# A change to a kernel

A Trainium2 kernel in raw Bass. Each change is traced through the code before it is run; then its result is given, and at the end why.

## The inputs

From the reference program:

~~~python
D_MODEL = 1024
BATCH = 1
SEQ = 2048
DEPTH = 1
DEC_BATCH = 1
DEC_SEQ = 32
PAST_LEN = 512
CHUNK = 64
MIX_WIDTH = D_MODEL
POOL_WIDTH = MIX_WIDTH // 2
POOL_WINDOWS = (2, 4, 8, 16)
POOL_GROUPS = len(POOL_WINDOWS)
POOL_GROUP_WIDTH = POOL_WIDTH // POOL_GROUPS
POOL_HIST = max(POOL_WINDOWS) - 1
SB_WIDTH = MIX_WIDTH - POOL_WIDTH
SB_HEAD_DIM = 64
SB_HEADS = SB_WIDTH // SB_HEAD_DIM
SB_SCALE = 1.0 / math.sqrt(SB_HEAD_DIM)
QBLOCK = 128
D_FF = int(math.ceil(8 * D_MODEL / 3 / 256)) * 256
DEEPNORM_ALPHA = (2 * DEPTH) ** 0.25
DEEPNORM_BETA = (8 * DEPTH) ** -0.25
LN_EPS = 1e-5
kernel_name = "pool_stickbreak_hybrid_stream_step"
_drawn_inputs = setup_inputs
def setup_inputs(seed: int = 0) -> dict:
    key = jax.random.key(seed)
    kk = jax.random.split(key, 20)
    f32 = jnp.float32
    nrm = lambda k, shape: jax.random.normal(k, shape, f32)
    v_col = jnp.concatenate([jnp.ones((POOL_WIDTH + 2 * SB_WIDTH,), f32),
                             jnp.full((SB_WIDTH,), DEEPNORM_BETA, f32)])
    return {
        "x_prompt": nrm(kk[0], (BATCH, SEQ, D_MODEL)),
        "x_sample": nrm(kk[1], (DEC_BATCH, DEC_SEQ, D_MODEL)),
        "cache_k": nrm(kk[2], (DEPTH, DEC_BATCH, PAST_LEN, SB_HEADS, SB_HEAD_DIM)),
        "cache_v": DEEPNORM_BETA * nrm(kk[3], (DEPTH, DEC_BATCH, PAST_LEN, SB_HEADS, SB_HEAD_DIM)),
        "state_pool": nrm(kk[4], (DEPTH, DEC_BATCH, POOL_HIST, POOL_WIDTH)),
        "c_prompt": nrm(kk[5], (BATCH, D_MODEL)),
        "c_sample": nrm(kk[6], (DEC_BATCH, D_MODEL)),
        "w_ada": 0.5 * D_MODEL ** -0.5 * nrm(kk[7], (DEPTH, D_MODEL, 6 * D_MODEL)),
        "b_ada": 0.02 * nrm(kk[8], (DEPTH, 6 * D_MODEL)),
        "w_in": D_MODEL ** -0.5 * nrm(kk[9], (DEPTH, D_MODEL, POOL_WIDTH + 3 * SB_WIDTH)) * v_col,
        "w_pool": POOL_GROUP_WIDTH ** -0.5 * nrm(kk[10], (DEPTH, POOL_GROUPS, POOL_GROUP_WIDTH, POOL_GROUP_WIDTH)),
        "pool_scale": 1.0 + 0.1 * nrm(kk[11], (DEPTH, POOL_WIDTH)),
        "w_o": DEEPNORM_BETA * MIX_WIDTH ** -0.5 * nrm(kk[12], (DEPTH, MIX_WIDTH, D_MODEL)),
        "ln1_g": 1.0 + 0.02 * nrm(kk[13], (DEPTH, D_MODEL)),
        "ln1_b": 0.02 * nrm(kk[14], (DEPTH, D_MODEL)),
        "w_gu": D_MODEL ** -0.5 * nrm(kk[15], (DEPTH, D_MODEL, 2 * D_FF)),
        "w_down": DEEPNORM_BETA * D_FF ** -0.5 * nrm(kk[16], (DEPTH, D_FF, D_MODEL)),
        "ln2_g": 1.0 + 0.02 * nrm(kk[17], (DEPTH, D_MODEL)),
        "ln2_b": 0.02 * nrm(kk[18], (DEPTH, D_MODEL)),
    }
def setup_inputs(seed=0):
    import zlib
    import numpy as np
    out = dict(_drawn_inputs(seed))
    spreads = {}
    factors = {'cache_k': 8.0,
     'cache_v': 7.297,
     'state_pool': 4.718,
     'pool_scale': 5.304,
     'ln1_g': 20.531,
     'ln1_b': 21.55,
     'ln2_g': 23.292,
     'ln2_b': 23.719,
     'w_gu': 3.612,
     'w_down': 3.615}
    for name, (base, spread) in spreads.items():
        noise = np.random.default_rng([zlib.crc32(name.encode()), seed]).standard_normal(out[name].shape)
        drawn = base * np.exp(spread * noise) if base else spread * noise
        out[name] = __import__('jax').numpy.asarray(drawn.astype(out[name].dtype))
    for name, factor in factors.items():
        out[name] = (out[name] * factor).astype(out[name].dtype)
    return out
~~~

## The kernel

This version passes the check below. Parts that the changes do not touch are left out, as marked.

~~~python
import concourse.bass as bass
from concourse import mybir
from contextlib import ExitStack
f32 = mybir.dt.float32
f16 = mybir.dt.float16
bf16 = mybir.dt.bfloat16
i32 = mybir.dt.int32
ALU = mybir.AluOpType
ACT = mybir.ActivationFunctionType
AX = mybir.AxisListType
RMAX = bass.bass_isa.ReduceOp.max
P = 128
D = 1024
KD = D // P
SEQ = 2048
NT = SEQ // P
TS = 32
# ... lines 18 to 21 left out
SBW = 512
HD = 64
NH = SBW // HD
# ... lines 25 to 27 left out
BLK = 512
# ... lines 29 to 31 left out
TOP = 14
# ... lines 33 to 35 left out
def encoder_step(nc, x_prompt, x_sample, cache_k, cache_v, state_pool, c_prompt, c_sample,
# ... lines 37 to 41 left out
    with ctx:
        def sb(name, shape, dt):
            return ctx.enter_context(nc.sbuf_tensor(name, shape, dt))
        def sem(name):
            return ctx.enter_context(nc.semaphore(name))
# ... lines 47 to 52 left out
        ident = sb("ident", [P, P], f32)
        ident_b = sb("ident_b", [P, P], bf16)
# ... lines 55 to 58 left out
        small = sb("small", [P, 112], f32)
        wmax = sb("wmax", [P, 40], f32)
        ones_r = sb("ones_r", [8, P], f32)
        hidden_t = sb("hidden_t", [P, NT + 1, KD, 2, P], f16)
        WORK = 33000
        work = sb("work", [P, WORK], f32)
        ps = ctx.enter_context(nc.psum_tensor("ps", [P, 8, 512], f32))
        def w32(at, n):
            assert at + n <= WORK, (at, n)
            return work[:, at:at + n]
        def w16(at, n):
            assert at + n // 2 <= WORK, (at, n)
            return work[:, at:at + n // 2].bitcast(f16)
        C_NEGHALF, C_SH, C_FH, C_SH2, C_FH2 = 0, 1, 2, 3, 4
        C_SGU, C_SWD, C_SWO, C_SMIX = 5, 6, 7, 8
        C_FGU, C_FWD, C_FWO, C_FMIX, C_SHID, C_FHID = 9, 10, 11, 12, 13, 14
        C_F1, C_F2, C_FWOMIX, C_FDOWN = 15, 16, 17, 18
        C_W = 20
        C_EPS = 19
        C_PSCALE = 24
# ... lines 79 to 81 left out
        C_TS, C_TF = 64, 72
        C_ZNOW = 61
        C_SPARE = 63
        C_Z = 80
        C_INV = 46
        def c1(i, n=1):
            return col[:, i:i + n]
        A_X = [w32(1024 * i, 1024) for i in range(6)] + [w32(22528, 1024), w32(23552, 1024)]
        A_WADA = w32(6144, 16384).rearrange("p (s k n) -> p s k n", s=8, k=KD)
        A_FULL = w32(24576, 4096).rearrange("p (q k n) -> p q k n", q=4, k=2)
        A_HISTROW = w32(28672, 512)
        A_CROW = w32(29184, 128)
        A_BROW = w32(29312, 128)
        A_CSIG = w32(29440, 16)
# ... lines 96 to 102 stand in the diff
        B_U = w32(10240, UW)
        B_S = [w32(12352, UW), w32(14464, UW)]
        B_THL = [w16(23360 + 2048 * s, 4096).rearrange("p (h t) -> p h t", h=2) for s in range(2)]
        B_VT = [w32(12352, TOK), w32(14464, TOK)]
# ... lines 107 to 112 left out
        C_Q = [w16(3072 * e, 2048) for e in range(2)]
        C_K = [w16(3072 * e + 1024, 4096).rearrange("p (h t) -> p h t", h=2) for e in range(2)]
        PRP = 2052
        C_PR = w32(6144, 4 * PRP)
# ... lines 117 to 125 stand in the diff
        C_KS = w32(23728, 128).rearrange("p (h t) -> p h t", h=4)
        C_VN = w32(23856, 512)
        C_SST = w32(24368, 128)
# ... lines 129 to 134 left out
        C_TRI = work[:, 32560:32816].bitcast(bf16)
        MOD_ROW = w32(32304, 256)
# ... lines 137 to 164 left out
        ct_mm, csig_set, ct_set = sem("ct_mm"), sem("csig_set"), sem("ct_set")
        ada_mm, ada_row, mod_turned = sem("ada_mm"), sem("ada_row"), sem("mod_turned")
# ... lines 167 to 184 left out
        vmax_set, mix_max, mix_ar, mix_set = sem("vmax_set"), sem("mix_max"), sem("mix_ar"), sem("mix_set")
        wm_in = [sem("wm_in0"), sem("wm_in1")]
        wm_done = sem("wm_done")
# ... lines 188 to 194 stand in the diff
                                                    sem("scan_set"), sem("prod_set"))
        at_mm, at_act, at_dve, av_mm = sem("at_mm"), sem("at_act"), sem("at_dve"), sem("av_mm")
        o_scaled, o_split, tri_set = sem("o_scaled"), sem("o_split"), sem("tri_set")
# ... lines 198 to 216 left out
        class Steps:
            def __init__(self, eng, sem_):
                self.eng, self.sem, self.n, self.reg, self.lo, self.per = eng, sem_, 0, None, 0, 0
            def done(self, ins):
                ins.then_inc(self.sem, 1)
                self.n += 1
# ... lines 223 to 234 left out
        def moving(k, hl, blk):
            if blk < 4:
                return hidden_t[:, 4 * blk:4 * blk + 4, k, hl, :]
            return hidden_t[:, NT, k, hl, 0:TS]
# ... lines 239 to 242 left out
        UNITS = [(b, kc) for b in range(4) for kc in range(b, -1, -1)]
        NU = len(UNITS)
        NTILE = 4 * NU * NH
        def tile_of(m):
            u, j = m // 4, m % 4
            b, kc = UNITS[u % NU]
            return u, u // NU, b, kc, j, (j + 1) * P if kc == b else BLK
# ... lines 250 to 255 stand in the diff
        ADA_AT = [NU * h + u for h in range(6) for u in (0, 3, 6)][1:17]
        FIN_TURN, FIN_SPREAD = 4 * (6 * NU + 1) + 1, 4 * (6 * NU + 3) + 1
        TOP_COL, TOP_DIAG = small[:, 16:17], small[:, 17:22]
# ... lines 259 to 289 left out
        nv_p = new_v_prompt[0, 0].rearrange("(i p) h d -> i p (h d)", p=P)
# ... lines 291 to 302 left out
        def _(sp):
# ... lines 304 to 306 left out
            def load_ada(s):
                sp.dma_start(A_WADA[:, s, :, :], w_ada_k[:, :, 256 * s:256 * (s + 1)]).then_inc(wada_in[s // 2], 16)
# ... lines 309 to 378 left out
            def load_qk(hp, e):
                r = slice(HD * e, HD * e + HD)
                for half in range(2):
                    rows = slice(HD * half, HD * half + HD)
                    sp.dma_start(C_Q[e][rows, :], q_hl_dram[hp, half, r, :]).then_inc(head_in[e], 16)
# ... lines 384 to 390 stand in the diff
                prompt, sample = (nk_p, nk_s) if c < 4 else (nv_p, nv_s)
                at = slice((c % 4) * P, (c % 4 + 1) * P)
                sp.wait_ge(kvt_out, m + 1)
# ... lines 394 to 451 left out
            def load_ada_piece(i):
                if i:
                    sp.wait_ge(z_mm, 4 * ADA_AT[i - 1] + 1)
                sp.dma_start(C_ADA, w_ada_k[:, :, 2 * D + 256 * i:2 * D + 256 * (i + 1)]).then_inc(ada_in, 16)
            w_o_k = w_o[0].rearrange("(k p) n -> k p n", p=P)
            load_ada_piece(0)
            load_pool(0)
            for h in range(NH):
                for i in range(16):
# ... lines 461 to 470 stand in the diff
                            load_ada_piece(i)
                if h % 2 == 0 and h < NH - 2:
                    load_pool(h // 2 + 1)
                if h == 6:
                    sp.wait_ge(pool_lo, 20)
# ... lines 476 to 482 stand in the diff
                        sp.dma_start(D_RAW[k], w_o_k[k]).then_inc(wo_raw, 16)
            sp.wait_ge(scan_set, NTILE)
            sp.wait_ge(prod_set, NTILE)
            sp.wait_ge(at_mm, NTILE)
# ... lines 487 to 491 left out
            sp.wait_ge(av_mm, NTILE)
# ... lines 493 to 566 left out
        def _(pool):
# ... lines 568 to 600 left out
            for c in range(1, 16):
                s = c % 2
                pool.wait_ge(w_mx, c + 1)
                all_max(small[:, 8 + s:9 + s], small[:, 6 + s:7 + s]).then_inc(w_ar, 1)
            pool.memset(c1(C_SPARE), 0.0)
            def product(m):
                u, h, b, kc, j, w = tile_of(m)
# ... lines 608 to 618 left out
            def head_split(blk, issued):
# ... lines 620 to 625 left out
                pool.wait_ge(o_scaled, blk + 1)
                own.done(pool.tensor_copy(dst[0], st))
                own.wait()
                pool.tensor_tensor(dst[1], st, dst[0], ALU.subtract).then_inc(o_split, 1)
# ... lines 630 to 638 left out
            def rstd_d(ready, done, n, s):
                pool.wait_ge(ready, n)
                rstd(D_STAT[s]).then_inc(done, 1)
            def lo_d(t, s, rows=P):
                pool.wait_ge(d_hi, t + 1)
                pool.tensor_tensor(hidden_t[:, t, :, 1, 0:rows], D_HF[s].rearrange("p (k t) -> p k t", k=KD)[:, :, 0:rows],
                                   hidden_t[:, t, :, 0, 0:rows], ALU.subtract).then_inc(d_lo, 1)
# ... lines 646 to 652 left out
            def lo_hid(grp, j, blk):
                cols, n = blk_cols(grp, blk), blk_width(grp, blk)
                pool.wait_ge(hid_hi, hid_n(grp, j, blk))
                pool.tensor_tensor(E_HID[:, j, 1, cols:cols + n], E_H[:, 0:n], E_HID[:, j, 0, cols:cols + n],
                                   ALU.subtract).then_inc(hid_lo, 1)
# ... lines 658 to 671 left out
        def _(act):
            act.wait_ge(ct_mm, 1)
            act.activation(A_CSIG, ps[:, 6, 0:16], ACT.Sigmoid).then_inc(csig_set, 1)
            def modulate(src_bank, full, t, s, vec, group, done, rows=P):
                for k in range(KD):
                    ins = act.activation(full[:, k * P:k * P + rows],
                                         ps[:, src_bank + k // 4, (k % 4) * P:(k % 4) * P + rows], ACT.Identity,
                                         scale=mod_t[:, vec + 1, k, group:group + 1],
                                         bias=mod_t[:, vec, k, group:group + 1])
                ins.then_inc(done, 1)
            def hi_part(t, full, full_done, hi_done, rows=P):
                act.wait_ge(full_done, t + 1)
                act.activation(hidden_t[:, t, :, 0, 0:rows], full.rearrange("p (k t) -> p k t", k=KD)[:, :, 0:rows],
                               ACT.Identity).then_inc(hi_done, 1)
            def full_a(g, k):
# ... lines 687 to 690 left out
                act.activation(A_FULL[:, k // 2, k % 2, :], ps[:, 4 + k % 4, :], ACT.Identity,
                               scale=mod_t[:, 1, k, 0:1], bias=mod_t[:, 0, k, 0:1]).then_inc(a_full, 1)
            def high_a(g, q):
                act.wait_ge(a_full, 8 * g + 2 * q + 2)
                act.activation(hidden_t[:, 4 * g:4 * g + 4, 2 * q:2 * q + 2, 0, :].rearrange("p i k t -> p k i t"),
                               A_FULL[:, q, :, :].rearrange("p k (i t) -> p k i t", t=P),
                               ACT.Identity).then_inc(a_hi, 1)
# ... lines 698 to 704 left out
            def sample_a():
                act.wait_ge(a_tr, 33)
                for k in range(KD):
                    ins = act.activation(A_SFULL[:, k, :], ps[:, 4, TS * k:TS * (k + 1)], ACT.Identity,
                                         scale=mod_t[:, 1, k, 1:2], bias=mod_t[:, 0, k, 1:2])
                ins.then_inc(a_full, 1)
                act.wait_ge(a_full, 33)
                act.activation(hidden_t[:, NT, :, 0, 0:TS], A_SFULL, ACT.Identity).then_inc(a_hi, 1)
            act.wait_ge(mod_set, 1)
            def w_split(c, s):
                act.wait_ge(w_s, c + 1)
                act.activation(B_HL[s][:, 0:KD * P], B_RAW[s], ACT.Identity,
                               scale=c1(C_W + 2 * s)).then_inc(w_hi, 1)
            def evac(c, s, dst, prompt_at=0, sample_at=SEQ):
                for blk in range(5):
# ... lines 720 to 722 left out
                    act.activation(dst[:, at:at + n], ps[:, blk, 0:n], ACT.Identity,
                                   scale=c1(C_W + 2 * s + 1)).then_inc(proj_out, 1)
            def wpool_evac(g):
                for blk in range(5):
# ... lines 727 to 729 left out
                    act.activation(B_S[g % 2][:, BLK * blk:BLK * blk + n], ps[:, 5 + m % 2, 0:n], ACT.Identity,
                                   scale=c1(C_PSCALE + g)).then_inc(wpool_out, 1)
# ... lines 732 to 745 left out
            def high_part(c, src):
                act.wait_ge(proj_out, 5 * c + 4)
                act.activation(B_THL[c % 2][:, 0, :], src[:, 0:SEQ], ACT.Identity,
                               scale=c1(C_TS + c - 4)).then_inc(t_hi, 1)
# ... lines 750 to 757 left out
            def evac_rows(c, s, blk):
                act.wait_ge(proj_mm, 5 * c + blk + 1)
                at, n = (BLK * blk, BLK) if blk < 4 else (SEQ, TS)
                act.activation(B_VT[s][:, at:at + n], ps[:, blk, 0:n], ACT.Identity,
                               scale=c1(C_W + 2 * s + 1)).then_inc(proj_out, 1)
            def rows_out(m):
# ... lines 764 to 767 left out
                act.activation(B_STG[m % 4][0:rows, 0:n], ps[0:rows, 5 + m % 2, 0:n], ACT.Identity).then_inc(kvt_out, 1)
# ... lines 769 to 799 left out
            def plus(m):
                u, h, b, kc, j, w = tile_of(m)
                n, z = pair_width(m), m % 4
                act.wait_ge(z_mm, m + 2)
                if u >= 3:
                    act.wait_ge(at_mm, 4 * u - 8)
# ... lines 806 to 808 left out
                act.activation(C_A[u % 3][:, j:j + 2, 0:n], ps[:, z:z + 2, 0:n], ACT.Sigmoid,
                               scale=c1(C_Z + 2 * (h // 2) + 1)).then_inc(be_set, 1)
                if j == 0 and u in ADA_AT:
# ... lines 812 to 844 stand in the diff
                    src = C_POOL[:, BLK * q:BLK * (q + 1)].rearrange("p (i t) -> p i t", t=P)
                    dst = hidden_t[:, 4 * q:4 * q + 4, g, 0, :]
                else:
                    src, dst = C_POOL[:, SEQ:TOK], hidden_t[:, NT, g, 0, 0:TS]
                act.activation(dst, src, ACT.Identity, scale=c1(C_SMIX)).then_inc(pool_hi, 1)
            def wo_high(k):
# ... lines 851 to 854 left out
                act.activation(D_WO[k][:, 0, :], D_RAW[k], ACT.Identity, scale=c1(C_SWO)).then_inc(wo_hi, 1)
# ... lines 856 to 860 left out
            blk = 0
            for m in range(NTILE + 9):
                if m % 2 == 0 and m + 2 < NTILE:
# ... lines 864 to 884 stand in the diff
                act.wait_ge(sz_mm, g + 1)
                for dst, sc in ((C_SP[g], -SCALE), (C_SA[g], SCALE)):
                    act.activation(dst[:, 0:PAST], ps[:, 6, 0:PAST], ACT.Sigmoid, scale=sc).then_inc(ssig, 1)
                    act.activation(dst[:, PAST:PAST + TS], ps[:, 7, 0:TS], ACT.Sigmoid, scale=sc).then_inc(ssig, 1)
# ... lines 889 to 894 left out
            def gu_split(n, s, used):
# ... lines 896 to 898 left out
                act.activation(E_GHL[s][:, 0, :, :, :], E_GRAW, ACT.Identity, scale=c1(C_SGU)).then_inc(gu_hi, 1)
            def hidden(grp, j, blk):
# ... lines 901 to 906 left out
                act.activation(E_SIG[:, 0:n], ps[:, 2 * blk, 0:n], ACT.Sigmoid, scale=c1(C_F1)).then_inc(sig_set, 1)
                act.wait_ge(hid_set, m)
                act.activation(E_HID[:, j, 0, cols:cols + n], E_H[:, 0:n], ACT.Identity).then_inc(hid_hi, 1)
# ... lines 910 to 914 left out
            def dn_split(g):
                act.wait_ge(wd_raw[g % 3], 16 * (g // 3 + 1))
                act.activation(E_DHL[slab_home(g)][:, 0, :], E_DRAW[g % 3], ACT.Identity,
                               scale=c1(C_SWD)).then_inc(wd_hi, 1)
                if g and g + 2 < 6 * NF and g % (2 * NF) not in (2 * NF - 2, 2 * NF - 1):
                    load_dn(g + 2)
            def gate_rows(b):
                act.wait_ge(g2_mm, b + 1)
                act.activation(E_G2[:, b, :], ps[:, 4 + 2 * b:6 + 2 * b, :].rearrange("p a n -> p (a n)"),
                               ACT.Identity).then_inc(g2_set, 1)
# ... lines 925 to 966 left out
        def _(v):
# ... lines 968 to 980 left out
            def stats(x, stat, rows, aggr):
                own.done(v.bn_stats(stat[0:rows, 0:6], x[0:rows, 0:512]))
                step(v.bn_stats(stat[0:rows, 6:12], x[0:rows, 512:1024]))
                v.memset(small[:, 64:65], 0.0)
# ... lines 985 to 988 left out
            def xhat_a(t, rows=P):
                x, stat = A_X[t % 8][0:rows, :], A_STAT[t % 8][0:rows, :]
                v.wait_ge(a_rstd, t + 1)
                v.tensor_scalar(x, x, stat[:, 12:13], stat[:, 15:16], ALU.subtract, ALU.mult).then_inc(a_xhat, 1)
            def low_a(g, q):
                v.wait_ge(a_hi, 4 * g + q + 1)
                hi, lo = [hidden_t[:, 4 * g:4 * g + 4, 2 * q:2 * q + 2, half, :].rearrange("p i k t -> p k i t")
# ... lines 996 to 1006 stand in the diff
            own.wait()
            v.memset(small[:, 64:65], 0.0).then_inc(ct_set, 1)
            def mod_scale(vec, top, s_col, f_col, bound):
                flat = [mod_t[:, vec + i, :, :].rearrange("p k b -> p (k b)") for i in range(2)]
                step(v.tensor_tensor(small[:, 4:5], top[:, 0:1], top[:, 1:2], ALU.add))
                step(v.tensor_scalar(c1(bound), small[:, 4:5], LN_ROOT, None, ALU.mult))
                pow2(c1(bound), c1(s_col), c1(f_col))
                own.done(v.tensor_scalar(flat[0], flat[0], c1(s_col), None, ALU.mult))
                return v.tensor_scalar(flat[1], flat[1], c1(s_col), None, ALU.mult)
            def mod_maxima(vec, dst):
                flat = [mod_t[:, vec + i, :, :].rearrange("p k b -> p (k b)") for i in range(2)]
                step(v.tensor_scalar(flat[1], flat[1], 1.0, None, ALU.add))
                own.done(abs_max(dst[:, 0:1], flat[0]))
# ... lines 1020 to 1026 stand in the diff
            ada_rows(0)
            stats_a(0)
            stats_a(1)
            ada_rows(1)
# ... lines 1031 to 1043 left out
            mod_maxima(0, small[:, 0:2]).then_inc(mod_max, 1)
# ... lines 1045 to 1048 left out
            mod_scale(0, small[:, 2:4], C_SH, C_FH, C_BOUND).then_inc(mod_set, 1)
            def prep_max(c):
# ... lines 1051 to 1054 left out
                abs_max(small[:, 6 + s:7 + s], B_RAW[s]).then_inc(w_mx, 1)
# ... lines 1056 to 1072 left out
            def prep_low(c):
                s = c % 2
                v.wait_ge(w_hi, c + 1)
                v.scalar_tensor_tensor(B_HL[s][:, KD * P:2 * KD * P], B_RAW[s], c1(C_W + 2 * s),
                                       B_HL[s][:, 0:KD * P], ALU.mult, ALU.subtract).then_inc(w_lo, 1)
            def pool_rows(g):
# ... lines 1079 to 1094 left out
                v.tensor_tensor(dst[:, 16:first], dst[:, 16:first], B_U[:, 16:first],
                                ALU.subtract).then_inc(pooled_set, 1)
# ... lines 1097 to 1103 left out
            def low_part(c, src):
                v.wait_ge(t_hi, c - 3)
                v.scalar_tensor_tensor(B_THL[c % 2][:, 1, :], src[:, 0:SEQ], c1(C_TS + c - 4), B_THL[c % 2][:, 0, :],
                                       ALU.mult, ALU.subtract).then_inc(t_lo, 1)
# ... lines 1108 to 1120 left out
            v.tensor_copy(small[:, 8:9], ps[:, 3, 4:5]).then_inc(w_ar, 1)
# ... lines 1122 to 1139 left out
            v.tensor_tensor(hidden_t[:, NT, :, 1, 0:TS], A_SFULL, hidden_t[:, NT, :, 0, 0:TS],
                            ALU.subtract).then_inc(a_lo, 1)
# ... lines 1142 to 1181 left out
            v.memset(small[:, 64:65], 0.0).then_inc(mix_max, 1)
            v.memset(small[:, 65:66], 0.0).then_inc(vmax_set, 1)
# ... lines 1184 to 1186 left out
            def mix_scale():
# ... lines 1188 to 1190 left out
                v.memset(small[:, 64:65], 0.0).then_inc(mix_set, 1)
            def scan(m):
                u, h, b, kc, j, w = tile_of(m)
                at = BLK * kc
# ... lines 1195 to 1199 left out
                if kc == b:
                    v.tensor_tensor_scan(row, ps[:, m % 4, w - 1::-1], C_TRI[:, 4 * P - 1:4 * P - w - 1 if j < 3 else None:-1],
                                         1.0, ALU.mult, ALU.max).then_inc(scan_set, 1)
# ... lines 1203 to 1213 stand in the diff
                                             ALU.add))
                if k == FIN_TURN:
# ... lines 1216 to 1236 stand in the diff
                    src = C_POOL[:, BLK * q:BLK * (q + 1)].rearrange("p (i t) -> p i t", t=P)
                    hi, lo = [hidden_t[:, 4 * q:4 * q + 4, g, half, :] for half in range(2)]
                else:
                    src = C_POOL[:, SEQ:TOK]
                    hi, lo = [hidden_t[:, NT, g, half, 0:TS] for half in range(2)]
                v.scalar_tensor_tensor(lo, src, c1(C_SMIX), hi, ALU.mult, ALU.subtract).then_inc(pool_lo, 1)
            def wo_low(k):
                v.wait_ge(wo_hi, k + 1)
                v.scalar_tensor_tensor(D_WO[k][:, 1, :], D_RAW[k], c1(C_SWO), D_WO[k][:, 0, :],
                                       ALU.mult, ALU.subtract).then_inc(wo_lo, 1)
            def fin_maxima():
                top = small[:, 86:91]
# ... lines 1249 to 1258 left out
            def fin_products():
# ... lines 1260 to 1263 left out
                own.done(v.tensor_tensor(c1(C_FDOWN), c1(C_FWD), c1(C_FHID), ALU.mult))
                step(v.tensor_tensor(c1(C_F1), c1(C_FGU), c1(C_FH2), ALU.mult))
                own.done(v.tensor_tensor(c1(C_F2), c1(C_F1), c1(C_SHID), ALU.mult))
# ... lines 1267 to 1270 left out
            for m in range(NTILE + 10):
                if m < NTILE:
                    scan(m)
                if m == 0:
# ... lines 1275 to 1292 stand in the diff
                    wo_low(m - NTILE + 2)
                if m == 224:
                    fin_maxima()
# ... lines 1296 to 1300 left out
            def keys_turned(hp):
                v.wait_ge(ck_mm, hp + 1)
                v.tensor_copy(C_CKT[:, hp, :], ps[:, 6 + hp % 2, :]).then_inc(ck_set, 1)
# ... lines 1304 to 1314 left out
            def sample_out():
# ... lines 1316 to 1319 left out
                v.tensor_tensor(hidden_t[:, NT, 4:8, 1, 0:TS], st, hidden_t[:, NT, 4:8, 0, 0:TS],
                                ALU.subtract).then_inc(so_split, 1)
# ... lines 1322 to 1328 left out
            def front_d(t):
# ... lines 1330 to 1336 left out
                v.scalar_tensor_tensor(D_R[s][r, :], D_X[s][r, :], ALPHA, D_R[s][r, :],
                                       ALU.mult, ALU.add).then_inc(d_res, 1)
                v.wait_ge(d_res, t + 1)
                stats(D_R[s], D_STAT[s], rows, d_aggr1)
            def xhat_d(t):
# ... lines 1342 to 1345 left out
                v.tensor_scalar(D_XH[s][r, :], D_X1[s][r, :], D_STAT[s][r, 12:13], D_STAT[s][r, 15:16],
                                ALU.subtract, ALU.mult).then_inc(d_xhat, 1)
            def back_d(t):
# ... lines 1349 to 1358 left out
                v.scalar_tensor_tensor(D_X1[s][r, :], D_R[s][r, :], stat[r, 15:16], D_LN1[1][r, :],
                                       ALU.mult, ALU.add).then_inc(d_x1, 1)
                v.wait_ge(d_x1, t + 1)
                stats(D_X1[s], stat, rows, d_aggr2)
            def gu_low(n, s):
                v.wait_ge(gu_hi, n + 1)
                v.scalar_tensor_tensor(E_GHL[s][:, 1, :, :, :].rearrange("p k w n -> p (k w n)"),
                                       E_GRAW.rearrange("p k w n -> p (k w n)"), c1(C_SGU),
                                       E_GHL[s][:, 0, :, :, :].rearrange("p k w n -> p (k w n)"),
                                       ALU.mult, ALU.subtract).then_inc(gu_lo, 1)
# ... lines 1369 to 1400 left out
            def dn_low(g):
                v.wait_ge(wd_hi, g + 1)
                home = E_DHL[slab_home(g)]
                v.scalar_tensor_tensor(home[:, 1, :], E_DRAW[g % 3], c1(C_SWD), home[:, 0, :],
                                       ALU.mult, ALU.subtract).then_inc(wd_lo, 1)
# ... lines 1406 to 1408 left out
            def summed(n):
# ... lines 1410 to 1418 left out
                v.scalar_tensor_tensor(E_X1[n % 3][r, :], E_X1[n % 3][r, :], ALPHA, E_TMP[r, :],
                                       ALU.mult, ALU.add).then_inc(e_res, 1)
# ... lines 1421 to 1424 left out
            def normed(n):
# ... lines 1426 to 1429 left out
                v.scalar_tensor_tensor(x, x, stat[:, 15:16], ln2_rows[r, 1, :],
                                       ALU.mult, ALU.add).then_inc(e_y, 1)
# ... lines 1432 to 1467 left out
        def _(pe):
            pe.wait_ge(consts_set, 1)
            pe.wait_ge(cond_in, 48)
            pe.transpose(ps[:, 6, 0:16], A_CROW[0:16, :], ident[0:16, 0:16]).then_inc(ct_mm, 1)
            pe.transpose(ps[:, 7, 64:112], A_BROW[0:48, :], ident[0:48, 0:48]).then_inc(ct_mm, 1)
            def turn_a(g, k):
# ... lines 1474 to 1477 left out
                for i in range(4):
                    mm = pe.transpose(ps[:, 4 + k % 4, P * i:P * (i + 1)], A_X[(4 * g + i) % 8][:, k * P:(k + 1) * P],
                                      ident[:, :])
                mm.then_inc(a_tr, 1)
            pe.wait_ge(ct_set, 1)
            for s in range(8):
                pe.wait_ge(wada_in[s // 2], 32)
# ... lines 1485 to 1499 stand in the diff
            pe.wait_ge(mod_max, 2)
            pe.matmul(ps[:, 3, 0:2], ones_r[0:2, :], TOP_DIAG[0:2, 0:2], start=True, stop=True).then_inc(mod_ar, 1)
            pe.wait_ge(w_mx, 1)
            pe.transpose(ps[0:1, 2, 64:192], small[:, 6:7], ident[:, :]).then_inc(w0_ar, 1)
# ... lines 1504 to 1588 left out
            def scores(m):
                u, h, b, kc, j, w = tile_of(m)
                e = h % 2
                qt = (4 * b + j) * P
                if m % (4 * NU) == 0:
                    pe.wait_ge(head_in[e], 64 * (h // 2) + 64)
                if m >= 4:
                    pe.wait_ge(scan_set, m - 3)
# ... lines 1597 to 1603 stand in the diff
                mm.then_inc(z_mm, 1)
            def turn_weights(k):
                u, h, b, kc, kt, w = tile_of(k)
                j0 = kt if kc == b else 0
# ... lines 1608 to 1618 stand in the diff
                if k == FIN_SPREAD:
                    pe.wait_ge(fin_max, 2)
                    pe.matmul(ps[:, 4 + k % 2, 0:5], ones_r[0:5, :], TOP_DIAG[0:5, 0:5], start=True, stop=True)
                for j in range(j0, 4):
                    mm = pe.transpose(ps[:, 4 + k % 2, j * P:(j + 1) * P], C_A[u % 3][:, j, kt * P:(kt + 1) * P],
                                      ident[:, :])
# ... lines 1625 to 1641 stand in the diff
                if k == 0:
                    pe.wait_ge(o_split, 29)
                    pe.wait_ge(scan_set, NTILE - 2)
                for n in range(2):
                    for xh, wh in TERMS:
                        mm = pe.matmul(ps[:, n, :], hidden_t[:, 0, k, xh, :], D_WO[k][:, wh, 512 * n:512 * (n + 1)],
# ... lines 1648 to 1658 left out
            pe.transpose(ps[0:1, 7, 0:P], small[:, 43:44], ident[:, :]).then_inc(mix_ar, 1)
            pe.wait_ge(mix_max, 2)
            pe.matmul(ps[:, 7, 256:257], ones_r[0:1, :], TOP_DIAG[0:1, 0:1], start=True, stop=True).then_inc(mix_ar, 1)
            for m in range(NTILE + 7):
                if m + 3 < NTILE:
                    scores(m + 3)
                if m == 5:
                    pe.wait_ge(kvt_out, 40)
# ... lines 1667 to 1673 stand in the diff
            first_mix(6)
            first_mix(7)
            def keys_turn(hp):
                pe.wait_ge(smp_in, 80)
                if hp >= 2:
                    pe.wait_ge(ck_set, hp - 1)
                for i in range(4):
                    mm = pe.transpose(ps[:, 6 + hp % 2, i * P:(i + 1) * P], C_CK[:, i, hp * P:(hp + 1) * P], ident[:, :])
# ... lines 1682 to 1694 left out
            def sample_turn(g):
# ... lines 1696 to 1701 left out
                pe.transpose(ps[0:TS, 7, 0:P], C_SA[g][:, PAST:PAST + TS], ident[:, :]).then_inc(sat_mm, 1)
            def sample_weigh():
                pe.wait_ge(sat_set, 4)
                for h in range(NH):
                    g, i, hp = h // 4, h % 4, h // 2
# ... lines 1707 to 1719 left out
            def turn(t, s, src, ready, done, bank0, free, rows=P):
# ... lines 1721 to 1725 left out
                mm.then_inc(done, 1)
# ... lines 1727 to 1743 left out
            pe.wait_ge(scan_set, NTILE)
            mix_out(1, 1)
            pe.wait_ge(o_scaled, 32)
# ... lines 1747 to 1853 left out
~~~

## The check

Each version is built for the chip and then run in the instruction-level simulator with its race detector on. The run must end, and the outputs must be finite and agree with the reference within bounds. A version can fail by a data race, a semaphore race, a deadlock, NaN or inf, wrong values, a read of memory that it has not written, or a refusal by the build. The simulator fills memory that was never written with NaN and refuses most reads of bytes that still belong to an earlier tile.

## Change 1, to the kernel above

~~~diff
--- before.py
+++ after.py
@@ -96,7 +96,8 @@
         A_STAT = [w32(29456 + 16 * i, 16) for i in range(8)]
         A_MROW = w32(29840, 2048)
         A_SFULL = w32(29584, 256).rearrange("p (k t) -> p k t", k=KD)
-        CT = small[:, 96:112].rearrange("p (b k) -> p b k", b=2)
+        CT = hidden_t[:, NT, :, 0, 64:128].bitcast(f32)
+        SEL = small[:, 24:26]
         B_RAW = [w32(6144, 1024), w32(7168, 1024)]
         B_HL = [w16(8192, 2048), w16(9216, 2048)]
         UW = 2112
@@ -117,9 +118,8 @@
         C_A = [w32(at, 2048).rearrange("p (j n) -> p j n", j=4) for at in (24624, 26672, 14352)]
         C_POOL = w32(16400, TOK)
         C_ADA = w32(18480, 2048).rearrange("p (k n) -> p k n", k=KD)
-        C_VRAW = [w32(20528 + D * e, D).rearrange("p (i c) -> p i c", c=HD) for e in range(2)]
-        C_VHL = w16(22576, 4096).rearrange("p (e i c) -> p e i c", e=2, i=NT)
-        C_AT = [w16(28720 + 512 * i, 1024).rearrange("p (h n) -> p h n", h=2) for i in range(4)]
+        C_V = [w32(22576 + D * e, D).rearrange("p (i c) -> p i c", c=HD) for e in range(2)]
+        C_AT = [w32(28720 + 512 * i, 512) for i in range(4)]
         C_ST = [w32(30768, 512), w32(31280, 512)]
         C_OLOW = w32(31792, 512)
         C_QS = w32(23600, 128).rearrange("p (h t) -> p h t", h=4)
@@ -188,7 +188,7 @@
         fin_max, fin_ar, fin_set = sem("fin_max"), sem("fin_ar"), sem("fin_set")
         out_small = sem("out_small")
         head_in = [sem("head_in0"), sem("head_in1")]
-        v_in, v_hi, v_lo, o_low = [sem("v_in0"), sem("v_in1")], sem("v_hi"), sem("v_lo"), sem("o_low")
+        v_in, o_low = [sem("v_in0"), sem("v_in1")], sem("o_low")
         pool_in, pool_hi, pool_lo = sem("pool_in"), sem("pool_hi"), sem("pool_lo")
         ada_in, mod_new = sem("ada_in"), sem("mod_new")
         z_mm, sg_set, be_set, scan_set, prod_set = (sem("z_mm"), sem("sg_set"), sem("be_set"),
@@ -250,6 +250,9 @@
         def pair_width(m):
             u, h, b, kc, j, w = tile_of(m)
             return 2 * P if kc == b and j < 2 else BLK
+        def copied(k):
+            by_dve = (k + 2) // 4
+            return (at_dve, by_dve) if k % 4 == 1 else (at_act, k + 1 - by_dve)
         def ends_block(k):
             u, h, b, kc, kt, w = tile_of(k)
             return kc == 0 and kt == 3
@@ -384,7 +387,7 @@
                     sp.dma_start(C_K[e][rows, :, :], k_hl_dram[hp, :, r, :].rearrange("h p t -> p h t")
                                  ).then_inc(head_in[e], 16)
             def load_v(hp, e):
-                sp.dma_start(C_VRAW[e], nv_p[:, :, bass.ds(hp * P + HD * e, HD)].rearrange("i p c -> p i c")
+                sp.dma_start(C_V[e], nv_p[:, :, bass.ds(hp * P + HD * e, HD)].rearrange("i p c -> p i c")
                              ).then_inc(v_in[e], 16)
             def store_row(m):
                 c, g, slot = m // 5, m % 5, m % 4
@@ -461,10 +464,10 @@
                     if i and ADA_AT[i - 1] == NU * h:
                         load_ada_piece(i)
                 if h and h + 1 < NH:
-                    sp.wait_ge(v_lo, h)
-                    load_v((h + 1) // 2, (h + 1) % 2)
                     sp.wait_ge(z_mm, 4 * NU * h)
                     load_qk((h + 1) // 2, (h + 1) % 2)
+                    sp.wait_ge(av_mm, 4 * NU * h)
+                    load_v((h + 1) // 2, (h + 1) % 2)
                 for u in (3, 6):
                     for i in range(16):
                         if i and ADA_AT[i - 1] == NU * h + u:
@@ -476,7 +479,6 @@
                     sp.wait_ge(at_mm, 4 * ADA_AT[15] + 4)
                 if h == 7:
                     sp.wait_ge(z_mm, 4 * NU * 7)
-                    sp.wait_ge(v_lo, 8)
                     for k in range(KD):
                         if k == 6:
                             sp.wait_ge(av_mm, 4 * NU * 7)
@@ -812,33 +814,28 @@
                     i = ADA_AT.index(u)
                     if i:
                         act.wait_ge(at_mm, 4 * ADA_AT[i - 1] + 2)
-                    act.activation(MOD_ROW[0:2, :], ps[0:2, 0, 256:512], ACT.Identity).then_inc(mod_new, 1)
+                    act.activation(MOD_ROW, ps[:, 0, 256:512], ACT.Identity).then_inc(mod_new, 1)
             def minus(m):
                 u, h, b, kc, j, w = tile_of(m)
                 n, z = pair_width(m), m % 4
                 act.wait_ge(be_set, m // 2 + 1)
                 act.activation(ps[:, z:z + 2, 0:n], ps[:, z:z + 2, 0:n], ACT.Sigmoid,
                                scale=c1(C_Z + 2 * (h // 2))).then_inc(sg_set, 1)
-            def at_high(k):
+            def at_copy(k):
                 u, h, b, kc, kt, w = tile_of(k)
                 j0 = kt * P if kc == b else 0
+                if k == 0:
+                    act.wait_ge(mix_set, 1)
                 act.wait_ge(at_mm, k + 1)
                 if k >= 4:
                     act.wait_ge(av_mm, k - 3)
-                act.activation(C_AT[k % 4][:, 0, j0:BLK], ps[:, 4 + k % 2, j0:BLK], ACT.Identity,
-                               scale=2.0 ** TOP).then_inc(at_act, 1)
-            def v_split(h):
-                e = h % 2
-                act.wait_ge(v_in[e], 16 * (h // 2) + 16)
-                if h >= 2:
-                    act.wait_ge(av_mm, 4 * NU * (h - 1))
-                act.activation(C_VHL[:, e, :, 0:HD], C_VRAW[e], ACT.Identity, scale=c1(C_SMIX)).then_inc(v_hi, 1)
+                act.activation(C_AT[k % 4][:, j0:BLK], ps[:, 4 + k % 2, j0:BLK], ACT.Identity,
+                               scale=c1(C_SMIX)).then_inc(at_act, 1)
             def head_low(blk, k):
                 act.wait_ge(av_mm, k + 1)
                 if blk:
                     act.wait_ge(o_scaled, blk)
-                act.activation(C_OLOW[0:HD, :], ps[HD:P, 6 + blk % 2, :], ACT.Identity,
-                               scale=2.0 ** -TOP).then_inc(o_low, 1)
+                act.activation(C_OLOW[0:HD, :], ps[HD:P, 6 + blk % 2, :], ACT.Identity).then_inc(o_low, 1)
             def pool_high(g, q):
                 act.wait_ge(pool_in, 16 * (g + 1))
                 if q < 4:
@@ -864,21 +861,14 @@
                     plus(m + 2)
                 if m % 2 == 1 and m + 1 < NTILE:
                     minus(m + 1)
-                if 5 <= m < NTILE + 5:
-                    at_high(m - 5)
+                if 5 <= m < NTILE + 5 and m % 4 != 2:
+                    at_copy(m - 5)
                 if m >= 8 and ends_block(m - 8):
                     head_low(blk, m - 8)
                     blk += 1
                 h, at = m // (4 * NU), m % (4 * NU)
                 if NTILE - 3 <= m < NTILE + 5:
                     wo_high(m - NTILE + 3)
-                if m == 2:
-                    act.wait_ge(mix_set, 1)
-                    v_split(0)
-                if m == 12:
-                    v_split(1)
-                if h >= 1 and h + 1 < NH and at == 17:
-                    v_split(h + 1)
                 if h < NH and h % 2 == 0 and 21 <= at < 31 and at % 2 == 1:
                     pool_high(h // 2, (at - 21) // 2)
             def sample_sigmoids(g):
@@ -996,11 +986,14 @@
                           for half in range(2)]
                 v.tensor_tensor(lo, A_FULL[:, q, :, :].rearrange("p k (i t) -> p k i t", t=P), hi,
                                 ALU.subtract).then_inc(a_lo, 1)
+            own.done(v.memset(CT, 0.0))
             for s in range(8):
                 own.done(v.memset(A_STAT[s], 1.0))
             own.wait()
             v.wait_ge(csig_set, 1)
-            v.tensor_tensor(CT.rearrange("p b k -> p (b k)"), ps[:, 6, 0:16], A_CSIG, ALU.mult).then_inc(ct_set, 1)
+            v.tensor_tensor(CT[:, :, 0:2], ps[:, 6, 0:16].rearrange("p (b k) -> p k b", b=2),
+                            A_CSIG.rearrange("p (b k) -> p k b", b=2), ALU.mult).then_inc(ct_set, 1)
+            own.done(v.tensor_reduce(SEL, ident.rearrange("p (i b) -> p b i", i=4)[:, 0:2, :], AX.X, ALU.add))
             v.wait_ge(ct_mm, 2)
             for b in range(2):
                 own.done(v.tensor_copy(mod_t.rearrange("p v k b -> p (v k) b")[:, :, b], ps[:, 7, 64:112]))
@@ -1020,7 +1013,7 @@
                 return abs_max(dst[:, 1:2], flat[1])
             def ada_rows(s):
                 v.wait_ge(ada_mm, s + 1)
-                v.tensor_copy(A_MROW[0:2, 256 * s:256 * (s + 1)], ps[0:2, s % 2, 0:256]).then_inc(ada_row, 1)
+                v.tensor_copy(A_MROW[:, 256 * s:256 * (s + 1)], ps[:, s % 2, 0:256]).then_inc(ada_row, 1)
             def top_of(turned, n):
                 step(v.tensor_reduce(TOP_COL[0:n, :], turned, AX.X, ALU.max))
                 return v.tensor_scalar(TOP_DIAG[0:n, 0:n], ident[0:n, 0:n], TOP_COL[0:n, :], None, ALU.mult)
@@ -1203,11 +1196,11 @@
                 else:
                     v.tensor_tensor_scan(row, ps[:, m % 4, w - 1::-1], row, PRJ[:, j, at + w:at + w + 1],
                                          ALU.mult, ALU.bypass).then_inc(scan_set, 1)
-            def at_low(k):
+            def at_copy(k):
                 u, h, b, kc, kt, w = tile_of(k)
                 j0 = kt * P if kc == b else 0
-                v.wait_ge(at_act, k + 1)
-                if kt == 1 and u in ADA_AT:
+                v.wait_ge(at_mm, k + 1)
+                if u in ADA_AT:
                     i = ADA_AT.index(u)
                     rows = mod_t[:, 2 + i // 4, 2 * (i % 4):2 * (i % 4) + 2, :]
                     own.done(v.tensor_tensor(rows, rows, ps[:, 4 + k % 2, 0:4].rearrange("p (k b) -> p k b", b=2),
@@ -1216,21 +1209,17 @@
                     top_of(ps[0:5, 4 + k % 2, 0:P], 5).then_inc(fin_max, 1)
                 if k == FIN_SPREAD:
                     v.tensor_copy(small[:, 91:96], ps[:, 4 + k % 2, 0:5]).then_inc(fin_ar, 1)
-                v.scalar_tensor_tensor(C_AT[k % 4][:, 1, j0:BLK], ps[:, 4 + k % 2, j0:BLK], 2.0 ** TOP,
-                                       C_AT[k % 4][:, 0, j0:BLK], ALU.mult, ALU.subtract).then_inc(at_dve, 1)
-            def v_low(h):
-                e = h % 2
-                v.wait_ge(v_hi, h + 1)
-                v.scalar_tensor_tensor(C_VHL[:, e, :, HD:P], C_VRAW[e], c1(C_SMIX), C_VHL[:, e, :, 0:HD],
-                                       ALU.mult, ALU.subtract).then_inc(v_lo, 1)
+                if k >= 4:
+                    v.wait_ge(av_mm, k - 3)
+                v.tensor_scalar(C_AT[k % 4][:, j0:BLK], ps[:, 4 + k % 2, j0:BLK], c1(C_SMIX), None,
+                                ALU.mult).then_inc(at_dve, 1)
             def head_out(blk):
                 h, b = blk // 4, blk % 4
                 r = slice(HD * (h % 2), HD * (h % 2) + HD)
                 v.wait_ge(o_low, blk + 1)
                 if blk >= 2:
                     v.wait_ge(o_split, blk - 1)
-                v.scalar_tensor_tensor(C_ST[b % 2][r, :], ps[0:HD, 6 + b % 2, :], 2.0 ** -TOP, C_OLOW[0:HD, :],
-                                       ALU.mult, ALU.add).then_inc(o_scaled, 1)
+                v.tensor_tensor(C_ST[b % 2][r, :], ps[0:HD, 6 + b % 2, :], C_OLOW[0:HD, :], ALU.add).then_inc(o_scaled, 1)
             def pool_low(g, q):
                 v.wait_ge(pool_hi, 5 * g + q + 1)
                 if q < 4:
@@ -1275,18 +1264,12 @@
                     mix_top()
                 if m == 1:
                     mix_scale()
-                if m == 3:
-                    v_low(0)
-                if 6 <= m < NTILE + 6:
-                    at_low(m - 6)
+                if 6 <= m < NTILE + 6 and m % 4 == 3:
+                    at_copy(m - 6)
                 if m >= 9 and ends_block(m - 9):
                     head_out(blk)
                     blk += 1
                 h, at = m // (4 * NU), m % (4 * NU)
-                if m == 14:
-                    v_low(1)
-                if h >= 1 and h + 1 < NH and at == 20:
-                    v_low(h + 1)
                 if h < NH and h % 2 == 0 and 23 <= at < 33 and at % 2 == 1:
                     pool_low(h // 2, (at - 23) // 2)
                 if NTILE - 2 <= m < NTILE + 6:
@@ -1485,15 +1468,16 @@
                 if s >= 2:
                     pe.wait_ge(ada_row, s - 1)
                 for k in range(KD):
-                    mm = pe.matmul(ps[0:2, s % 2, 0:256], CT[:, :, k], A_WADA[:, s, k, :],
-                                   start=(k == 0), stop=(k == KD - 1))
+                    at = TS * (k % 4)
+                    mm = pe.matmul(ps[at:at + TS, s % 2, 0:256], CT[:, k, :], A_WADA[:, s, k, :],
+                                   start=(k < 4), stop=(k >= 4))
                 mm.then_inc(ada_mm, 1)
             pe.wait_ge(ct_set, 2)
             for k in range(4):
                 turn_a(0, k)
             pe.wait_ge(ada_row, 8)
             for q in range(16):
-                mm = pe.transpose(ps[:, 2, 2 * q:2 * q + 2], A_MROW[0:2, q * P:(q + 1) * P], ident[0:2, 0:2])
+                mm = pe.matmul(ps[:, 2, 2 * q:2 * q + 2], A_MROW[:, q * P:(q + 1) * P], SEL, start=True, stop=True)
             mm.then_inc(mod_turned, 1)
             pe.wait_ge(mod_max, 1)
             pe.transpose(ps[0:2, 2, 64:192], small[:, 0:2], ident[:, :]).then_inc(mod_ar, 1)
@@ -1597,7 +1581,8 @@
                 if j == 0 and u in ADA_AT:
                     pe.wait_ge(ada_in, 16 * (ADA_AT.index(u) + 1))
                     for d in range(KD):
-                        pe.matmul(ps[0:2, 0, 256:512], CT[:, :, d], C_ADA[:, d, :], start=(d == 0), stop=(d == KD - 1))
+                        at = TS * (d % 4)
+                        pe.matmul(ps[at:at + TS, 0, 256:512], CT[:, d, :], C_ADA[:, d, :], start=(d < 4), stop=(d >= 4))
                 for half in range(2):
                     mm = pe.matmul(ps[:, m % 4, 0:w], C_Q[e][:, qt:qt + P], C_K[e][:, half, BLK * kc:BLK * kc + w],
                                    start=(half == 0), stop=(half == 1))
@@ -1608,11 +1593,12 @@
                 if kt == 0:
                     pe.wait_ge(prod_set, k + 4)
                 if k >= 2:
-                    pe.wait_ge(at_dve, k - 1)
+                    pe.wait_ge(*copied(k - 2))
                 if kt == 1 and u in ADA_AT:
                     pe.wait_ge(mod_new, ADA_AT.index(u) + 1)
                     for q in range(2):
-                        pe.transpose(ps[:, 4 + k % 2, 2 * q:2 * q + 2], MOD_ROW[0:2, q * P:(q + 1) * P], ident[0:2, 0:2])
+                        pe.matmul(ps[:, 4 + k % 2, 2 * q:2 * q + 2], MOD_ROW[:, q * P:(q + 1) * P], SEL,
+                                  start=True, stop=True)
                 if k == FIN_TURN:
                     pe.wait_ge(fin_max, 1)
                     pe.transpose(ps[0:5, 4 + k % 2, 0:P], small[:, 86:91], ident[:, :])
@@ -1625,17 +1611,19 @@
                 mm.then_inc(at_mm, 1)
             def weigh(k):
                 u, h, b, kc, kt, w = tile_of(k)
-                e = h % 2
+                e, r = h % 2, HD * (kt % 2)
                 j0 = kt * P if kc == b else 0
-                pe.wait_ge(at_dve, k + 1)
+                pe.wait_ge(*copied(k))
                 if k % (4 * NU) == 0:
-                    pe.wait_ge(v_lo, h + 1)
+                    pe.wait_ge(v_in[e], 16 * (h // 2) + 16)
                 if kc == b and kt == 0 and 4 * h + b >= 2:
                     pe.wait_ge(o_scaled, 4 * h + b - 1)
-                pe.matmul(ps[:, 6 + b % 2, j0:BLK], C_VHL[:, e, 4 * kc + kt, :], C_AT[k % 4][:, 0, j0:BLK],
-                          start=(kc == b and kt == 0), stop=(kc == 0 and kt == 3), skip_group_check=True)
-                pe.matmul(ps[0:HD, 6 + b % 2, j0:BLK], C_VHL[:, e, 4 * kc + kt, 0:HD], C_AT[k % 4][:, 1, j0:BLK],
-                          start=False, stop=(kc == 0 and kt == 3), skip_group_check=True).then_inc(av_mm, 1)
+                if kc == b and kt == 1:
+                    pe.matmul(ps[HD:P, 6 + b % 2, 0:P], C_TRI[:, 0:HD], ident_b[:, :], start=True, stop=False,
+                              skip_group_check=True)
+                pe.matmul(ps[r:r + HD, 6 + b % 2, j0:BLK], C_V[e][:, 4 * kc + kt, :], C_AT[k % 4][:, j0:BLK],
+                          start=(kc == b and kt < 2), stop=(kc == 0 and kt >= 2),
+                          skip_group_check=True).then_inc(av_mm, 1)
             def first_mix(k):
                 pe.wait_ge(wo_hi, k + 1)
                 pe.wait_ge(wo_lo, k + 1)
@@ -1667,7 +1655,8 @@
                     pe.wait_ge(mix_set, 1)
                 if 5 <= m < NTILE + 5:
                     turn_weights(m - 5)
-                if m >= 7:
+                if m >= 8 and m % 2 == 0:
+                    weigh(m - 8)
                     weigh(m - 7)
                 if m >= NTILE + 1:
                     first_mix(m - NTILE - 1)
~~~

### Trace

1. The diff in order.
 - `CT` moves from `small[:, 96:112]` to `hidden_t[:, NT, :, 0, 64:128].bitcast(f32)`, shape [P, 8, 32]. `SEL` is new at `small[:, 24:26]`.
 - `C_VRAW` and `C_VHL` become `C_V`, fp32, 22576 to 24624. `C_AT` is four fp32 slots of 512.
 - Semaphores `v_hi` and `v_lo` go.
 - `copied(k)` is new and picks `at_dve` or `at_act` with a count.
 - Sync queue: `load_v` now waits on `av_mm`, and one `v_lo` wait goes.
 - ScalarE: `MOD_ROW` is written over all partitions. `at_high` becomes `at_copy` on most k. `v_split` goes, and the `head_low` scale goes.
 - VectorE: `CT` memset, `CT` product, `SEL` reduce, `ada_rows` over all partitions. `at_low` becomes `at_copy` on a quarter of k. `v_low` goes.
 - TensorE: ada matmuls go in four 32-partition quadrants, `SEL` matmuls replace transposes, `turn_weights` and `weigh` wait through `copied`, `weigh` uses two halves of banks 6/7, and weighs run in pairs.

2. `CT`. Per k there are 64 f16, which is 32 fp32; the k stride of 256 f16 becomes 128 fp32 and the offset is even. Printed writers of `hidden_t[:, NT, ...]` use `0:TS`, so columns 64 to 127 are separate. The memset is followed by `own.wait()`, then the product, then `ct_set`; PE waits `ct_set` 1. Does the read see zeros in columns 2 to 31? Yes, `own.wait()` precedes the incrementing instruction.

3. Ada matmuls. k = 0..3 start at partitions 0, 32, 64, 96 with `start=True`; k = 4..7 add to the same quadrants. The Trainium skill's PSUM page says `first_mm` clears bank × written quadrants only, so k = 1 does not clear k = 0's bits. All 128 partitions are written before `ada_rows` reads them. The in-loop form uses columns 256:512 of bank 0 at units 0, 3, 6, which are diagonal with j = 0, w = 128 and pair width 256, so these columns are otherwise free.

4. `SEL`. `ident` viewed as (i b) with i=4 and b=32, summed over i, gives 1 where p % 32 = b. The matmul thus sums rows b, 32+b, 64+b, 96+b, which is the sum over the four quadrants. Is `ident` ready for VectorE? `csig_set` follows `ct_mm`, which follows PE's `consts_set` wait. Is `SEL` finished before PE reads it? The reduce is `own.done`, then `own.wait()` precedes the second `ct_set` increment, and PE waits `ct_set` 2. That closes it. Whether omitted lines use `small[:, 24:26]` is not shown.

5. `MOD_ROW`, 32304 to 32560, ends where `C_TRI` begins and `C_OLOW` ends at 32304. The write waits `at_mm` ≥ 4·ADA_AT[i-1]+2, past the previous PE read at k = 4u+1. Closed.

6. Who copies which k. ScalarE runs `at_copy(m - 5)` when m % 4 != 2, so it skips m = 6, 10, ..., k = 1, 5, .... VectorE runs `at_copy(m - 6)` when m % 4 == 3, so m = 7, 11, ..., k = 1, 5, .... The two sets partition all k. The ADA sum, FIN_TURN = 4·61+1 = 245 and FIN_SPREAD = 4·63+1 = 253 are all k % 4 == 1, so VectorE meets each.

7. Does `copied(k)` give the right counts? `by_dve = (k + 2) // 4`, returned as `(at_dve, by_dve) if k % 4 == 1 else (at_act, k + 1 - by_dve)`.
 - k=0: by_dve 0, `at_act` 1. Copy 0 is the first. Right.
 - k=2: by_dve 1, `at_act` 2. Copies 0 and 2. Right.
 - k=3: `at_act` 3. k=4: by_dve 1, `at_act` 4. Right.
 - k=1: (1+2)//4 = 0, so the wait is `at_dve` ≥ 0. VectorE's copy 1 raises `at_dve` to 1. The wait is one short.
 - k=5: 7//4 = 1, but copy 5 makes it 2. Short again.
 - k=317: 319//4 = 79, but copy 317 is number 80. Short at the last trip as well.

8. Consequences. In `weigh(1)`, `pe.wait_ge(*copied(k))` waits for nothing, then PE reads `C_AT[1][:, 128:512]`, which VectorE's `v.tensor_scalar(C_AT[k % 4][:, j0:BLK], ...)` writes. In `turn_weights(3)`, `copied(1)` also waits for nothing, then PE transposes into bank 4 + 3 % 2 = 5, which VectorE's copy 1 reads.

9. Does another wait order them? PE iteration m = 8 issues `scores(11)`, `turn_weights(3)`, `weigh(0)`, `weigh(1)`.
 - `scores(11)` waits `scan_set` ≥ 8, met by `scan(7)`. In VectorE's iteration 7, `scan(7)` comes before `at_copy(1)`, so the wait precedes the copy.
 - `turn_weights(3)` has kt = 3, so no `prod_set` wait.
 - `weigh(0)` waits `at_act` 1. ScalarE's copy 0 waits only `at_mm` 1 and `mix_set`.
 - `v_in` and `o_scaled` do not follow copy 1: `o_scaled` is not waited on for the first two blocks.
 - The earlier `prod_set` ≥ 4 at k = 0 concerns Pool products of tiles 0 to 3, which cannot depend on VectorE's copy 1.
 No printed edge makes copy 1 complete before these PE instructions. For k = 5, the waits reach copy 1 and `scan(11)`, again before copy 5 in VectorE's order. The suspicion stands.

10. Could it be a hang instead? The short wait is weaker, so it blocks nothing. VectorE's `at_copy(5)` waits `av_mm` ≥ 2, met by `weigh(1)`, which PE reaches at m = 8; `turn_weights(5)` comes at m = 10. No cycle appears.

11. Remaining places. `weigh` puts even kt in partitions 0:64 and odd kt in 64:128; each half starts at kt 0 or 1 of the diagonal. The dummy matmul fills the upper half's columns 0:128 with `C_TRI` data, wanted as zero; the omitted fill of `C_TRI` decides that. The next `start=True` clears bits but not data, and the first later write to columns 0:128, where the block has one, overwrites. `head_out` takes one PSUM and one SBUF input, which is legal. `C_V` slot e is reloaded after `av_mm` 4·NU·h, when head h-1, its last reader, is done.

12. `SMIX` scaling now enters the `C_AT` copies rather than V. ScalarE waits `mix_set` at k = 0; VectorE runs its own `mix_scale` at m = 1 before its first copy, and the `pow2` in it ends with `own.wait()` after writing the scale. Closed.

13. Weighing. The off-by-one in `copied` for k % 4 == 1 leaves VectorE's copy unordered both against PE's overwrite of bank 5 and against PE's read of `C_AT[1]`. It is missing at every such k, first at `turn_weights(3)`, then `weigh(1)`. The race detector needs no unlucky timing to see unordered accesses. Stale or wrong values would be a later symptom. The forecast is a data race.

Verdict before the run: it fails with a data race (chance of passing: 4 in 100).

### Result

The version failed with a data race.

~~~text
PsumBankConflict: PSUM bank conflict (core 0): DVE READ(ps) and the earlier PE WRITE(ps) both use PSUM bank 5, partitions 0-31, and nothing orders them: the earlier instruction is PE instruction #2346 and engine DVE is only synchronized with PE instructions through #2339.
Prior Instruction I-14042 :  PE Matmult wait:S[at_dve]>=0 out=[dt.float32@ps_set+2944:[[4096, 128], [1, 128]]] in=[dt.float32@ident_set:[[128, 128], [1, 128]], dt.float32@work_set+26544:[[33000, 128], [1, 128]]] start_tensor_calc=True stop_tensor_calc=True is_transpose=True tile_size=(128, 128) tile_position=(0, 0)  update:S[at_mm]++1
Current Instruction I-7733 : DVE TensorScalarPtr wait:S[at_mm]>=2 out=[dt.float32@work_set+29360:[[33000, 128], [1, 384]]] in=[dt.float32@ps_set+2688:[[4096, 128], [1, 384]], dt.float32@col_set+8:[[88, 128], [1, 1]]] op0=AluOpType.mult reverse0=False op1=AluOpType.bypass reverse1=False apply_transpose=False is_tensor_scalar_addr=False is_scalar_tensor_tensor=False is_tensor_tensor_scan=False negate_second_output=False  update:S[at_dve]++1
~~~

## Trying a fix

Step 7 found it: `copied(1)` yields `at_dve` ≥ 0, the wait on PE's transpose of `turn_weights(3)` into bank 5, still read by the DVE copy waiting `at_mm` ≥ 2. Only the rounding needs repair; both callers, `turn_weights` and `weigh`, share it.

~~~diff
--- before.py
+++ after.py
@@ -252,5 +252,5 @@
             return 2 * P if kc == b and j < 2 else BLK
         def copied(k):
-            by_dve = (k + 2) // 4
+            by_dve = (k + 3) // 4
             return (at_dve, by_dve) if k % 4 == 1 else (at_act, k + 1 - by_dve)
         def ends_block(k):
~~~

Copies 0 through k include (k + 3) // 4 made by VectorE: 0, 1, 1, 1, 1, 2 for k = 0 to 5. The `at_act` counts stay as they were, and each `at_dve` count rises by one. VectorE's copy 1 needs only `turn_weights(1)` and `scan(7)`, both reachable before PE iteration 8, and copy 5 needs `weigh(1)`, so no cycle shows. Left-out waits on `at_dve` and the left-out fill of `C_TRI` remain the risk. Chance of passing: 88 in 100.

The patched version passed the check.

The pass confirms that the corrected count orders both users of `copied` and that no wait hangs; the patched version was not run on a chip. The patch cures the fault: each `at_dve` wait now includes copy k itself, which both users need, so it adds no surplus order. The split of the copies between ScalarE and VectorE stays whole. The printed lines show no other place to mend.

## Why change 1 failed

Two engines on one PSUM bank and quadrant must be ordered, by the message and the Trainium skill's PSUM page. Before the change VectorE's `at_low` raised `at_dve` at every k, so `at_dve` ≥ k - 1 and ≥ k + 1 were exact. A chip is exposed too (not run): the transpose can collide with the read or replace columns 384:512 before it, and `weigh(1)` can read `C_AT[1]` before it is written.

The trace in hindsight. The forecast was right and the cause is the real one. Step 7 decided it by counting VectorE's copies; step 8 named the pair that the message confirms, and step 9 showed that `scores(11)` reaches only `scan(7)`, issued ahead of copy 1. The `weigh(1)` read of `C_AT[1]` is a second effect of the same count; the message does not name it, and the repair removes it as well. The pass of the patched version settles, for the simulator's check, the doubts left on omitted lines: other uses of `small[:, 24:26]` in step 4 and the contents of `C_TRI` in step 11.

To carry over. When a copy loop is split between two engines and a helper computes each engine's semaphore count, evaluate the helper at every index of one full period of the split, the first index of each engine's share included, and compare it with the number of that engine's increments up to and including that index. A first index alone can be right while a later one is short.
